# A change to a kernel

A Trainium2 kernel in raw Bass. Each change is traced through the code before it is run; then its result is given, and at the end why.

## The inputs

From the reference program:

~~~python
D_MODEL = 1024
BATCH = 1
SEQ = 256
DEPTH = 2
GRID_W = 64
CTX_LEN = 256
N_EVEN = (DEPTH + 1) // 2
N_ODD = DEPTH // 2
C_HYENA = D_MODEL // 2
C_NA = D_MODEL - C_HYENA
NA_HEAD_DIM = 32
NA_HEADS = C_NA // NA_HEAD_DIM
NA_WIN_R = 8
NA_WIN_C = 16
NA_QB = 16
NA_BAND = NA_QB + NA_WIN_C
HYENA_ORDER = 2
HYENA_SHORT = 3
HYENA_EMB = 33
HYENA_BANDS = (HYENA_EMB - 1) // 2
HYENA_FILTER_HID = 64
HYENA_FAST_DECAY = 0.3
HYENA_SLOW_DECAY = 1.5
HYENA_TARGET = 1e-2
F_GROUPS = 4
D_FF = 2816
N_EXPERTS = 8
TOP_K = 2
D_FF_EXPERT = 3584
N_MOD = 6
EPS = 1e-6
NEG_INF = -1e30
N_MIXERS = 2
N_RET = (DEPTH + 1) // 2
N_S5 = DEPTH // 2
RET_HEADS = 4
RET_DK = D_MODEL // RET_HEADS
RET_DV = 2 * RET_DK
RET_QK = RET_HEADS * RET_DK
RET_V = RET_HEADS * RET_DV
RET_PROJ = 2 * RET_QK + 2 * RET_V
RET_CHUNK = 128
ROPE_BASE = 10000.0
S5_GROUP = 16
S5_GROUPS = D_MODEL // S5_GROUP
S5_STATE = 64
DT_MIN = 1e-3
DT_MAX = 1e-1
CONV_W = 3
_drawn_inputs = setup_inputs
def setup_inputs(seed=0):
    out = dict(first_inputs(seed))
    for name, value in second_inputs(seed + 1).items():
        if name != "x":
            out[name + "_2"] = value
    return out
def setup_inputs(seed=0):
    import zlib
    import numpy as np
    out = dict(_drawn_inputs(seed))
    spreads = {}
    factors = {'hy_f_b1': 2.96,
     'hy_f_b2': 3.605,
     'na_rpb': 4.767,
     's5_lam_re_2': 64.0,
     's5_log_dt_2': 120.672,
     's5_b_re_2': 192.016,
     's5_b_im_2': 23.382,
     's5_c_re_2': 172.856,
     's5_c_im_2': 25.269,
     'ffn_conv_b_2': 5.171,
     'final_norm_g_2': 22.693,
     'hy_f_freq': 3.258,
     's5_lam_im_2': 5.511,
     'hy_short_b': 2.702,
     'b_router': 2.708}
    for name, (base, spread) in spreads.items():
        noise = np.random.default_rng([zlib.crc32(name.encode()), seed]).standard_normal(out[name].shape)
        drawn = base * np.exp(spread * noise) if base else spread * noise
        out[name] = __import__('jax').numpy.asarray(drawn.astype(out[name].dtype))
    for name, factor in factors.items():
        out[name] = (out[name] * factor).astype(out[name].dtype)
    return out
~~~

## The kernel

This version passes the check below. Parts that the changes do not touch are left out, as marked.

~~~python
import math
from contextlib import ExitStack
import numpy as np
import concourse.bass as bass
from concourse import mybir
F32 = mybir.dt.float32
F32R = mybir.dt.float32r
I32 = mybir.dt.int32
U32 = mybir.dt.uint32
ACT = mybir.ActivationFunctionType
ALU = mybir.AluOpType
AX = mybir.AxisListType
P = 128
D = 1024
KD = D // P
SEQ = 256
# ... lines 17 to 19 left out
BANK = 512
# ... lines 21 to 32 left out
FF = 2816
# ... lines 34 to 41 left out
S5_TILES = D // S5_GROUP * S5_STATE // P
RING = 7
# ... lines 44 to 50 left out
class Chain:
    def __init__(self, eng, own):
        self.eng, self.own, self.n = eng, own, {}
    def step(self, ins, sem=None):
        sem = sem or self.own
        self.n[sem.name] = self.n.get(sem.name, 0) + 1
        ins.then_inc(sem, 1)
        return sem, self.n[sem.name]
    def link(self, ins, sem=None):
        self.eng.wait_ge(*self.step(ins, sem))
class LoopChain:
    def __init__(self, eng, own, rnd, per):
        self.eng, self.own, self.rnd, self.per, self.n = eng, own, rnd, per, 0
    def link(self, ins):
        self.n += 1
        ins.then_inc(self.own, 1)
        self.eng.wait_ge(self.own, self.rnd * self.per + self.n)
class Stream:
# ... lines 69 to 71 left out
        self.first = {}
        for i, it in enumerate(items):
            self.first.setdefault(it[0], i)
    def need(self, pe, i):
        pe.wait_ge(self.landed[i % RING], 16 * (self.earlier[i % RING] + i // RING + 1))
    def wait_done(self, eng, i):
        eng.wait_ge(self.done, self.done_earlier + i + 1)
ADA_GROUPS = N_MOD * D // TILE
# ... lines 80 to 82 left out
    return (name, w[:, 256 * j:256 * (j + 1)], 8)
def half_tiles(name, w, col):
    return [(name, w[BANK * h:BANK * (h + 1), col:col + BANK], 4) for h in range(2)]
def row_tiles(name, w):
# ... lines 87 to 99 stand in the diff
        def sb(name, shape, dt=F32):
            return ctx.enter_context(nc.sbuf_tensor(name, shape, dt))
        sems = {}
        def sem(name):
            if name not in sems:
                sems[name] = ctx.enter_context(nc.semaphore(name))
            return sems[name]
# ... lines 107 to 118 left out
        landed = [sem(f"landed{i}") for i in range(RING)]
        sa = Stream(items, landed, sem("tiles_done"), [0] * RING, 0)
        moe_first = len(items)
        moe_tiles = moe_order()
        assert len(moe_tiles) % RING == 0
        wb = A["ada_w_2"]
        ri, wu, wd = A["ret_w_in_2"][0], A["ffn_w_up_2"], A["ffn_w_down_2"]
        def conv_ffn_tiles(layer):
            tiles = []
            for j in range(FF // 256):
                tiles += [col_tile(f"cf_up{layer}", wu[layer], FF // 256 + j), col_tile(f"cf_up{layer}", wu[layer], j)]
            return tiles + row_tiles(f"cf_down{layer}", wd[layer])
# ... lines 131 to 138 left out
        sbm = Stream(items, [sem(f"landed_b{i}") for i in range(RING)], sem("tiles_done"), [0] * RING, moe_first)
        ring = sb("ring", [P, RING, TILE])
        X = sb("X", [P, TT, D])
        H = sb("H", [P, TT, D])
        HT = sb("HT", [P, KD, SEQ])
        ad_at = nc.sbuf_base
        AD = sb("AD", [P, N_MOD * D])
        G = sb("G", [P, D])
# ... lines 147 to 149 left out
        ident = sb("ident", [P, P])
# ... lines 151 to 157 left out
        PS = [ctx.enter_context(nc.psum_tensor(f"bank{i}", [P, BANK], F32)) for i in range(8)]
# ... lines 159 to 167 left out
        def slot(i):
            return ring[:, i % RING, :]
        def cols_of(i, k):
            return slot(i).rearrange("p (k n) -> p k n", k=k)
        def bank(i, a=None):
            return PS[i][:, :] if a is None else PS[i][:, :].rearrange("p (a b) -> p a b", a=a)
# ... lines 174 to 193 left out
        def ada_part(i):
            return AD[:, D * i:D * (i + 1)]
        ZC = at(0, HY_CHUNKS, SEQ)
        ACX = at(0, D)
        GX = at(2 * D, D)
# ... lines 199 to 210 left out
        CX = at(8192, TT, D)
# ... lines 212 to 234 left out
        ADA_SLOTS, ADA_N = 3, N_MOD * D // BANK
        ADA_ACC = {1: at(10240, N_MOD * D), 2: at(16384, N_MOD * D), 3: at(16384, N_MOD * D)}
# ... lines 237 to 239 left out
        def ada_plan(first, last):
            tiles, begin = 3 * (FF // 256), RING - 1
            return {i: begin + (i - first) * (tiles - begin) // (last - first) for i in range(first, last)}
# ... lines 243 to 258 left out
        NARROW, WIDE, EXTRA = 64, P, 32
# ... lines 260 to 268 left out
        MHTH = [parts(f"hidden_high{i}", arena_at, 8192 + 512 * i, 4, P) for i in range(2)]
        MHTL = [parts(f"hidden_low{i}", arena_at, 9216 + 512 * i, 4, P) for i in range(2)]
        MHTN = [at(10240 + 256 * i, 2, P) for i in range(2)]
        MHTX = [at(10752 + P * i, P) for i in range(2)]
        XGF = at(11008, KD, NARROW)
        XGX = at(11520, KD, EXTRA)
        XGH = parts("tokens_high", ad_at, 0, KD, P)
        XGL = parts("tokens_low", ad_at, D, KD, P)
        PM, PMX = at(11776, TT, P), at(12032, TT, EXTRA)
# ... lines 278 to 280 left out
        YE, YEX = at(13632, D), at(14656, SEQ)
        GTN, GTX = at(14912, BANK), at(15424, SEQ)
        WR = at(15680, KD, EXPERTS)
        BR8 = at(15744, EXPERTS)
        IOTA, IOTAN, IOTAX, BEFORE = (at(15752 + P * i, P) for i in range(4))
        CUR = at(16264, 4)
# ... lines 287 to 293 stand in the diff
            return v if len(shape) == 1 else v.rearrange("p (a b) -> p a b", b=shape[1])
        LG, M8, IDXF, MASK = (in_ad(TT * E8 * i, TT, E8) for i in range(4))
        IDX = in_ad(TT * E8 * 4, TT, E8).bitcast(U32)
        OH = [in_ad(TT * E8 * (5 + i), TT, E8) for i in range(2)]
# ... lines 298 to 303 left out
        EID_R = in_ad(720 + 2 * TT * NEXT, COLS)
        NT = len(moe_tiles)
        HALVES = 2 * NT
        tile_at = {t: i for i, t in enumerate(moe_tiles)}
# ... lines 308 to 314 stand in the diff
            n_wide = eng.value_load(small_i[0:1, COLS + 1:COLS + 2], min_val=1, max_val=E8 - 1)
            with eng.Fori(0, n_narrow) as g:
                narrow(g)
# ... lines 318 to 320 left out
        def tile_landed(eng, g, i):
            j = moe_first + i
            eng.wait_ge(sa.landed[j % RING], g * (16 * NT // RING) + 16 * (j // RING + 1))
        def tile_wait(eng, g, i):
            eng.wait_ge(sem("tile_used"), g * NT + (RING + i + 1))
        def used_wait(eng, j, half):
            eng.wait_ge(sem("w_used"), j * HALVES + (USED_FREE + half + 1))
        def moe_load(act, e, i):
            kind, c, h = moe_tiles[i]
            if kind == "w2":
                src = A["moe_w2"][0].rearrange("e r n -> (e r) n")[bass.ds(e * FFE + (BANK * c + 256 * h), 256), :]
            else:
                src = A["moe_" + kind][0].rearrange("e r n -> (e r) n")[bass.ds(e * D + BANK * h, BANK), BANK * c:BANK * (c + 1)]
            j = moe_first + i
            act.dma_start(cols_of(j, 2 if kind == "w2" else 4), src.rearrange("(k p) n -> p k n", p=P)).then_inc(sa.landed[j % RING], 16)
# ... lines 336 to 343 left out
        def moe_tensor(pe):
# ... lines 345 to 354 left out
            pe.matmul(PS[4][:, 0:1], ident[:, :], ones[:, 0:1], start=True, stop=True).then_inc(sem("w_used"), USED_FREE)
            pe.matmul(PS[4][:, 1:2], ident[:, :], ones[:, 0:1], start=True, stop=True).then_inc(sem("tile_used"), RING)
            def gather():
# ... lines 358 to 361 left out
                mm.then_inc(sem("gather_done"), 1)
            def turn_gates():
                for i, pg in enumerate((PGW, PGN)):
                    for t in range(TT):
                        mm = pe.transpose(PS[3][:, SEQ * i + P * t:SEQ * i + P * t + P], pg[:, t, :], ident[:, :])
                mm.then_inc(sem("gate_turned"), 1)
            pe.wait_ge(sem("pick_ready"), 1)
            gather()
            turn_gates()
            for i in range(4):
# ... lines 372 to 430 stand in the diff
                        mm = pe.matmul(bank(4 + 2 * t + n), PGT[64 * n:64 * n + 64, 1, P * t:P * t + P], YE[64 * n:64 * n + 64, 0:BANK],
                                       start=True, stop=True)
                mm.then_inc(sem("scattered"), 1)
            def wide(g, j):
                def product(kind, c, q, b):
                    half = half_of(kind, c, q)
                    w_high, w_low = WH[half % SPLIT], WL[half % SPLIT]
                    pe.wait_ge(sem("w_lo"), j * HALVES + (half + 1))
                    for m in range(2):
                        if kind == "w2":
                            high, low, k, n = MHTH[c % 2], MHTL[c % 2], q, m
                            first, last = c == 0 and q == 0, c == MOE_CHUNKS - 1 and q == 3
                        else:
                            high, low, k, n = XGH, XGL, 2 * q + m, 0
                            first, last = k == 0, k == KD - 1
                        cols = slice(BANK * m, BANK * m + BANK)
                        o = bank(b + n)
                        pe.matmul(o, low[:, k, :], w_high[:, cols], start=first, stop=False)
# ... lines 449 to 471 stand in the diff
                        mm = pe.matmul(PS[1][:, 32 * k:32 * k + 32], H[:, t, P * k:P * k + P], PMX[:, t, :], start=t == 0, stop=t == TT - 1)
                mm.then_inc(sem("extra_gathered"), 1)
# ... lines 474 to 511 stand in the diff
                        mm = pe.matmul(bank(4 + 2 * t + n), PGT[:, 0, P * t:P * t + P], YE[:, BANK * n:BANK * n + BANK],
                                       start=True, stop=False)
                for odd in range(2):
# ... lines 515 to 525 left out
            pe.matmul(PS[2][:, 0:1], ident[:, :], ones[:, 0:1], start=True, stop=True).then_inc(sem("moe_done"), 1)
            pe.wait_ge(sem("moe_added"), 1)
        def moe_scalar(act, ch):
# ... lines 529 to 531 left out
            def tokens_high():
                for i in range(2):
                    act.activation(XGF[:, 4 * i:4 * i + 4, :], bank(i, 4)[:, :, 0:NARROW], ACT.Copy)
                for i in range(2):
                    ins = act.activation(XGH[:, 4 * i:4 * i + 4, :], bank(i, 4), ACT.Copy)
                ins.then_inc(sem("xg_high"), 1)
            act.wait_ge(sem("route_ready"), 4)
            first = act.value_load(small_i[0:1, 0:1], min_val=0, max_val=EXPERTS - 1)
            sa.wait_done(act, moe_first - 1)
            for i in range(AHEAD):
                moe_load(act, first, i)
            act.wait_ge(sem("gather_done"), 1)
            tokens_high()
            def experts_of(g):
                return [act.value_load(small_i[0:1, bass.ds(g + i, 1)], min_val=0, max_val=EXPERTS - 1) for i in range(2)]
            def load_ahead(g, now, after, i):
                tile_wait(act, g, i + AHEAD - RING)
# ... lines 549 to 561 stand in the diff
                        act.activation(MS[c % 2][:, 0:SEQ], PS[c % 2][:, 0:SEQ], ACT.Silu).then_inc(sem("moe_silu"), 1)
# ... lines 563 to 578 stand in the diff
                    for q in range(first, last):
                        half = half_of(kind, c, q)
                        i = half // 2
                        if half % 2 == 0:
                            tile_landed(act, g, i)
                            load_ahead(g, now, after, i)
                        used_wait(act, j, half - SPLIT)
# ... lines 586 to 628 stand in the diff
            act.activation(GT1[:, 0, :], M8[:, 0, :], ACT.Copy).then_inc(sem("ring_free"), 1)
        def moe_vector(dve, ch):
            link = ch.link
# ... lines 632 to 673 left out
            for total, kind in ((SUM0, KIND0), (SUM1, KIND1)):
                link(dve.tensor_tensor_scan(total, ones[:, 0:CAND], kind, 0.0, ALU.mult, ALU.add))
# ... lines 676 to 700 left out
            def pick(lk, col):
# ... lines 702 to 704 left out
                for t in range(TT):
# ... lines 706 to 710 left out
                    ins = dve.tensor_scalar(PM[:, t, :], IOTA, where, None, ALU.is_equal)
                ins.then_inc(sem("pick_ready"), 1)
            def tokens_low():
                dve.tensor_tensor(out=XGL[:, 0:4, :], in0=bank(0, 4), in1=XGH[:, 0:4, :], op=ALU.subtract)
                dve.tensor_tensor(out=XGL[:, 4:8, :], in0=bank(1, 4), in1=XGH[:, 4:8, :], op=ALU.subtract).then_inc(sem("xg_low"), 1)
            pick(link, slice(0, 1))
            dve.wait_ge(sem("xg_high"), 1)
            tokens_low()
            def add_scattered():
                for t in range(TT):
                    for n in range(2):
                        x = X[:, t, BANK * n:BANK * n + BANK]
                        ins = dve.tensor_tensor(out=x, in0=x, in1=bank(4 + 2 * t + n), op=ALU.add)
                return ins
            def begin_round(g):
                dve.wait_ge(sem("scattered"), g + 1)
                add_scattered().then_inc(sem("x_added"), 1)
                dve.wait_ge(sem("gate_turned"), g + 1)
                dve.tensor_copy(PGT, bank(3, 2)).then_inc(sem("pgt_ready"), 1)
# ... lines 730 to 733 left out
            def narrow(g):
                begin_round(g)
                for c in range(MOE_CHUNKS):
                    tile_wait(dve, g, tile_at["w3", c, 1])
                    dve.wait_ge(sem("moe_silu"), g * MOE_CHUNKS + (c + 1))
                    m = MS[c % 2][:, 0:SEQ]
                    dve.tensor_tensor(out=m, in0=m, in1=PS[2 + c % 2][:, 0:SEQ], op=ALU.mult).then_inc(sem("moe_hid"), 1)
                    if c == 3:
                        next_pick(g)
                dve.wait_ge(sem("xg_high"), g + 2)
                tokens_low()
                tile_wait(dve, g, NT - 1)
                dve.tensor_tensor(out=YE[:, 0:BANK], in0=bank(4), in1=GTN, op=ALU.mult).then_inc(sem("ye_ready"), 1)
                dve.wait_ge(sem("x_added"), g + 1)
            def wide(g, j):
                def split(kind, c, first=0, last=4):
                    for q in range(first, last):
                        half = half_of(kind, c, q)
                        i = moe_first + half // 2
                        dve.wait_ge(sem("w_high"), j * HALVES + (half + 1))
                        dve.tensor_tensor(out=WL[half % SPLIT][:, :], in0=slot(i)[:, HALF * (half % 2):HALF * (half % 2) + HALF],
                                          in1=WH[half % SPLIT][:, :], op=ALU.subtract).then_inc(sem("w_lo"), 1)
                def hidden_low(c):
                    dve.wait_ge(sem("hid_high"), j * MOE_CHUNKS + (c + 1))
                    dve.tensor_tensor(out=MHTL[c % 2][:, :, :], in0=bank(7, 4), in1=MHTH[c % 2][:, :, :], op=ALU.subtract)\
                        .then_inc(sem("hid_low"), 1)
                dve.wait_ge(sem("extra_gathered"), 2 * j + 2)
# ... lines 761 to 791 stand in the diff
                for n in range(2):
                    c = slice(BANK * n, BANK * n + BANK)
                    ins = dve.tensor_tensor(out=YE[:, c], in0=bank(4 + n), in1=ada_part(5)[:, c], op=ALU.mult)
                tile_wait(dve, g, NT - 1)
                ins = dve.tensor_tensor(out=YEX, in0=PS[6][:, 0:SEQ], in1=GTX, op=ALU.mult)
                ins.then_inc(sem("ye_ready"), 1)
                dve.wait_ge(sem("x_added"), g + 1)
# ... lines 799 to 829 left out
        SV = at(17408, 2, SEQ)
        SW = [at(o, 2, SEQ) for o in (19136, 19648, 16384, 16896)]
# ... lines 832 to 903 left out
        def ret_turn_evac(act, ch, h):
            for t in range(TT):
                act.wait_ge(sem("ret_turned"), 2 * h + t + 1)
                ch.step(act.activation(OTT[:, 4 * h:4 * h + 4, P * t:P * t + P], bank(4 + t, 4), ACT.Copy), sem("ott_ready"))
# ... lines 908 to 917 left out
        def s5_vector(dve, ch, tt, ts, stt, to_period, gain_of, scale_shift, turn_evac, ada_evac):
# ... lines 919 to 953 left out
            for j in range(S5_TILES):
# ... lines 955 to 966 left out
                for s in range(2):
                    ins = dve.tensor_tensor_scan(SW[j % 4][:, s, :], mag[:, j:j + 1].to_broadcast([P, SEQ]), SV[:, s, :], 0.0,
                                                 ALU.mult, ALU.add)
                ins.then_inc(sem("s5_w"), 1)
# ... lines 971 to 976 left out
            for t in range(TT):
                for n in range(2):
# ... lines 979 to 981 left out
                    tt(GLT, GLT, AD[:, 2 * D + BANK * n:2 * D + BANK * n + BANK], ALU.mult)
# ... lines 983 to 985 left out
        def _(sp):
            def load(st, i, after=None):
                if i >= RING:
                    st.wait_done(sp, i - RING)
                name, src, k = st.items[i]
                sp.dma_start(slot(i).rearrange("p (k n) -> p k n", k=k),
                             src.rearrange("(k p) n -> p k n", p=P)).then_inc(st.landed[i % RING], 16)
# ... lines 993 to 999 left out
            def load_with_ada(st, i, base, plan, x_count):
                load(st, i)
                halves = [k for k, after in plan.items() if after == i - base]
                if halves and i - base == RING - 1:
# ... lines 1004 to 1025 left out
        def _(pool):
# ... lines 1027 to 1030 left out
            pool.dma_start(ident[:, :], A["t_ident"]).then_inc(sem("ident_landed"), 16)
# ... lines 1032 to 1076 left out
        def _(pe):
            def turn(name):
                i = TURN[name]
                for t in range(TT):
                    pe.wait_ge(sem("norm_h"), 2 * i + t + 1)
                    for half in range(2):
                        for q in range(4):
                            k = 4 * half + q
                            mm = pe.transpose(PS[2 * t + half][:, P * q:P * q + P], H[:, t, P * k:P * k + P], ident[:, :])
# ... lines 1086 to 1109 left out
            def columns(st, i, b, src):
                w = cols_of(i, 8)
# ... lines 1112 to 1116 left out
            def rows_out(st, name, lhs, tiles, wait=None):
                base = st.first[name]
                for j in range(tiles):
# ... lines 1120 to 1123 left out
                    w = cols_of(i, 2)
                    for t in range(TT):
                        for k in range(2):
                            for n in range(2):
                                mm = pe.matmul(bank(4 + 2 * t + n), lhs(2 * j + k)[:, P * t:P * t + P], w[:, k, BANK * n:BANK * n + BANK],
                                               start=j + k == 0, stop=j == tiles - 1 and k == 1)
                        if j == tiles - 1 and t == 0:
# ... lines 1131 to 1214 left out
            for h in range(2):
                sa.need(pe, base + h)
                w = cols_of(base + h, 4)
# ... lines 1218 to 1223 left out
            for o in range(2):
# ... lines 1225 to 1229 left out
                for t in range(TT):
                    for c in range(4):
                        mm = pe.transpose(PS[t][:, P * c:P * c + P], ZC[:, c, P * t:P * t + P], ident[:, :])
# ... lines 1233 to 1263 left out
            for it in range(NA):
# ... lines 1265 to 1272 left out
                for kc in range(4):
                    mm = pe.transpose(PS[2 + it % 2][:, P * kc:P * kc + P], NP[it % 2][:, P * kc:P * kc + P], ident[:, :])
# ... lines 1275 to 1280 left out
            for t in range(TT):
                pe.wait_ge(sem("na_norm"), t + 1)
                for k in range(4):
                    mm = pe.transpose(PS[6 + t][:, P * k:P * k + P], NO[:, t, P * k:P * k + P], ident[:, :])
# ... lines 1285 to 1330 left out
            for n in range(8):
                if n >= 2:
                    pe.wait_ge(sem("vg_ready"), 2 * (n - 1))
                for h in range(2):
                    i = base + 2 * n + h
                    sbm.need(pe, i)
                    w = cols_of(i, 4)
# ... lines 1338 to 1353 left out
            def ret_turn(h):
                pe.wait_ge(sem("ret_gated"), 2 * (h + 1))
                for t in range(TT):
                    if h >= 1:
                        pe.wait_ge(sem("ott_ready"), 2 * (h - 1) + t + 1)
                    for q in range(4):
                        mm = pe.transpose(PS[4 + t][:, P * q:P * q + P], SG[:, t, h, P * q:P * q + P], ident[:, :])
# ... lines 1361 to 1427 left out
        def _(act):
            ch = Chain(act, sem("act_chain"))
            def input_stats(x, landed, scratch, deviation):
                act.wait_ge(sem(landed), 16)
                for t in range(TT):
                    ch.link(act.activation(scratch[:, t, :], x[:, t, :], ACT.Square, accum_out=ss[:, t:t + 1]))
                    ch.step(act.activation(deviation[:, t:t + 1], ss[:, t:t + 1], ACT.Sqrt, scale=1.0 / D, bias=eps), sem("norm_std"))
            def mod_evac(g, first):
                act.wait_ge(sem("mod_spread"), g + 1)
                for j in range(2):
                    ch.step(act.activation(first[:, BANK * j:BANK * (j + 1)], bank(j), ACT.Copy), sem("mod_act"))
            def norm_stats(x, count=None, addition=None):
                ch.step(act.activation(ss[:, 2:3], eps, ACT.Sqrt))
                for t in range(TT):
                    if addition is not None and t == 0:
                        act.wait_ge(sem("x_part"), 3 * addition + 2)
                    elif count is not None:
                        act.wait_ge(sem("x_ready"), count)
                    ch.link(act.activation(H[:, t, :], x[:, t, :], ACT.Square, accum_out=ss[:, t:t + 1]))
                    ch.step(act.activation(std[:, t:t + 1], ss[:, t:t + 1], ACT.Sqrt, scale=1.0 / D, bias=eps), sem("norm_std"))
            def turn_evac(name, dst):
                i = TURN[name]
                for t in range(TT):
                    act.wait_ge(sem("norm_turned"), 4 * i + 2 * t + 1)
                    ch.step(act.activation(dst[:, 0:4, P * t:P * t + P], bank(2 * t, 4), ACT.Copy), sem("ht_act"))
            def ada_evac(a):
                for n in range(1, ADA_N, 2):
                    act.wait_ge(sem("ada_summed"), ADA_N * (a - 1) + n + 1)
                    ch.step(act.activation(AD[:, BANK * n:BANK * (n + 1)], bank(n % 4), ACT.Copy), sem("ada_odd"))
            def gated_ffn(st, up, hid_base, conv=None):
                base = st.first[up]
                for j in range(FF // 256):
# ... lines 1460 to 1463 left out
                    if conv is None:
                        ch.step(act.activation(SIL[j % 2], bank(b, 2), ACT.Silu), sem("silu_done"))
                    else:
# ... lines 1467 to 1471 left out
                        ch.step(act.activation(SIL[j % 2], GC[j % 2], ACT.Silu), sem("silu_done"))
# ... lines 1473 to 1481 left out
            ch.step(act.activation(csil, vec[:, 0:24], ACT.Silu), sem("c_silu"))
# ... lines 1483 to 1493 left out
            for i in range(4):
                act.wait_ge(sem("ks_done"), i + 1)
                ch.step(act.activation(KS[:, 0, i, :], bank(4 + i), ACT.Copy), sem("ks_ready"))
            turn_evac("hy", HT)
            for i in range(4, 8):
                act.wait_ge(sem("ks_done"), i + 1)
                ch.step(act.activation(KS[:, 1, i % 4, :], bank(i), ACT.Copy), sem("ks_ready"))
# ... lines 1501 to 1511 left out
            for j in range(2):
                sa.wait_done(act, base + j)
                for m in range(2):
                    src = PS[4 + j][:, SEQ * m:SEQ * m + SEQ].rearrange("p (r c) -> p r c", c=GRID_W)
                    dst = QT[:, 2 * j + m, :].rearrange("p (r c) -> p r c", c=GRID_W)[:, :, ::-1]
                    ins = act.activation(dst, src, ACT.Copy)
                ch.step(ins, sem("qkv_ready"))
            base = sa.first["k_in"]
            for j in range(2):
                sa.wait_done(act, base + j)
                for s, dst in enumerate((KT, KCT)):
                    ch.step(act.activation(dst[:, 2 * j:2 * j + 2, :], bank((6 if j == 0 else 0) + s, 2), ACT.Copy), sem("qkv_ready"))
            sa.wait_done(act, sa.first["v_in"] + 1)
            for s in range(4):
                ch.step(act.activation((V if s < 2 else VC)[:, s % 2, :], bank(2 + s), ACT.Copy), sem("qkv_ready"))
            for o in range(2):
                for t in range(TT):
                    act.wait_ge(sem("hy_turned"), 2 * o + t + 1)
                    ch.step(act.activation(VT[:, t, :], bank(t), ACT.Copy), sem("hy_vt"))
            def context_scores(it):
# ... lines 1532 to 1534 left out
                ch.step(act.activation(NS[it % 2][:, SEQ:2 * SEQ], PS[it % 2][:, SEQ:2 * SEQ], ACT.Copy, scale=HEAD_DIM ** -0.5), sem("na_ctx"))
            context_scores(0)
            for it in range(TT * HEADS):
# ... lines 1538 to 1547 left out
                ch.step(act.activation(NPT[it % 2], bank(2 + it % 2, 4), ACT.Copy), sem("na_pt"))
            mod_evac(2, ada_part(2))
            for t in range(TT):
                act.wait_ge(sem("na_o_turned"), t + 1)
                for k in range(4):
                    src = PS[6 + t][:, P * k:P * k + P].rearrange("p (r c) -> p r c", c=GRID_W)
                    dst = YT[:, 4 + k, P * t:P * t + P].rearrange("p (r c) -> p r c", c=GRID_W)[:, :, ::-1]
                    ins = act.activation(dst, src, ACT.Copy)
                ch.step(ins, sem("yt_na"))
# ... lines 1557 to 1563 left out
            for i in range(0, 8, 2):
                act.wait_ge(sem("four_feat"), i + 1)
                ch.step(act.activation(FAB[:, i // 4, i % 4, :], bank(i), ACT.Copy), sem("four_ab_act"))
            for f in range(4):
                act.wait_ge(sem("four_feat"), f + 9)
                ch.step(act.activation(FYT[:, 2 * f:2 * f + 2, :], bank(f, 2), ACT.Copy), sem("four_ab_act"))
# ... lines 1570 to 1582 left out
            for n in range(8):
                sbm.wait_done(act, base + 2 * n + 1)
                for t in range(TT):
                    dst = (RV if n < 4 else SG)[:, t, n % 4, :]
                    ch.step(act.activation(dst, bank(2 + 2 * (n % 2) + t), ACT.Copy if n < 4 else ACT.Silu), sem("vg_ready"))
# ... lines 1588 to 1606 left out
            for j in range(4):
                sbm.wait_done(act, base + j)
                ch.step(act.activation(UT[:, 2 * j:2 * j + 2, :], bank(4 + j, 2), ACT.Copy), sem("s5_u"))
# ... lines 1610 to 1627 left out
        def _(dve):
# ... lines 1629 to 1707 left out
            def gated_ffn(st, up, hid_base, conv=None, ada={}):
                base = st.first[up]
                for j in range(FF // 256):
                    b = 2 * (j % 2)
                    for i, after in ada.items():
                        if 2 * j - 2 < after - (RING - 1) <= 2 * j:
# ... lines 1714 to 1726 left out
                for i, after in ada.items():
                    if after - (RING - 1) > 2 * (FF // 256) - 2:
# ... lines 1729 to 1735 left out
            for i in range(2):
                link(dve.tensor_reduce(pick_row[:, i:i + 1], ident[:, :].rearrange("p (q r) -> p r q", r=32)[:, i, :], AX.X, ALU.add))
# ... lines 1738 to 1979 left out
~~~

## The check

Each version is built for the chip and then run in the instruction-level simulator with its race detector on. The run must end, and the outputs must be finite and agree with the reference within bounds. A version can fail by a data race, a semaphore race, a deadlock, NaN or inf, wrong values, a read of memory that it has not written, or a refusal by the build. The simulator fills memory that was never written with NaN and refuses most reads of bytes that still belong to an earlier tile.

## Change 1, to the kernel above

~~~diff
--- before.py
+++ after.py
@@ -87,13 +87,14 @@
     rows = TILE * P // w.shape[1]
     return [(name, w[rows * j:rows * (j + 1), :], rows // P) for j in range(w.shape[0] // rows)]
 MOE_CHUNKS = FFE // BANK
-MOE_STEPS = MOE_CHUNKS + 2
+MOE_STEPS = MOE_CHUNKS + 1
 def moe_order():
     order = []
     for c in range(MOE_STEPS):
-        for name, chunk in (("w1", c), ("w2", c - 2), ("w3", c)):
-            if 0 <= chunk < MOE_CHUNKS:
-                order += [(name, chunk, 0), (name, chunk, 1)]
+        if c < MOE_CHUNKS:
+            order += [(name, c, h) for h in range(2) for name in ("w1", "w3")]
+        if c >= 1:
+            order += [("w2", c - 1, 0), ("w2", c - 1, 1)]
     return order
 def build(nc, A, out):
     with ExitStack() as ctx:
@@ -287,7 +288,7 @@
         PW = at(16268, 6, TT)
         hidden = HT[:, :, :].rearrange("p a b -> p (a b)")
         MS = [hidden[:, BANK * i:BANK * (i + 1)] for i in range(2)]
-        MSX = [hidden[:, D + P * i:D + P * (i + 1)] for i in range(2)]
+        MSX = [hidden[:, D + SEQ * i:D + SEQ * (i + 1)] for i in range(2)]
         def in_ad(off, *shape):
             n = int(np.prod(shape))
             v = AD[:, 4 * D + off:4 * D + off + n]
@@ -308,7 +309,7 @@
         USED_FREE = SPLIT
         def half_of(kind, c, q):
             return 2 * tile_at[kind, c, 0] + q
-        AHEAD = 4
+        AHEAD = 3
         def all_rounds(eng, narrow, wide):
             eng.wait_ge(sem("route_ready"), 4)
             n_narrow = eng.value_load(small_i[0:1, COLS:COLS + 1], min_val=1, max_val=E8 - 1)
@@ -372,59 +373,52 @@
                 mm = pe.matmul(bank(4 + i), PGT[:, 0, 0:P], H[:, 0, 0:BANK], start=True, stop=True)
             mm.then_inc(sem("scattered"), 1)
             def narrow(g):
+                def turn_hidden(c):
+                    if c == 0:
+                        pe.wait_ge(sem("x_added"), g + 1)
+                    else:
+                        pe.wait_ge(sem("hid_turned"), g * MOE_CHUNKS + c)
+                    pe.wait_ge(sem("moe_hid"), g * MOE_CHUNKS + (c + 1))
+                    for b in range(2):
+                        o = SEQ * (c % 2) + P * b
+                        mm = pe.transpose(PS[7][:, o:o + P], MS[c % 2][:, P * b:P * b + P], ident[:, :])
+                    mm.then_inc(sem("moe_turned"), 1)
                 pe.wait_ge(sem("xg_low"), g + 1)
                 for c in range(MOE_STEPS):
                     if c < MOE_CHUNKS:
                         if c >= 2:
-                            pe.wait_ge(sem("moe_silu"), g * MOE_CHUNKS + (c - 1))
+                            pe.wait_ge(sem("moe_hid"), g * MOE_CHUNKS + (c - 1))
                         for h in range(2):
-                            i = tile_at["w1", c, h]
-                            tile_landed(pe, g, i)
-                            w = cols_of(moe_first + i, 4)
-                            for k in range(4):
-                                for n in range(2):
-                                    mm = pe.matmul(PS[c % 2][64 * n:64 * n + 64, 0:SEQ], XGF[:, 4 * h + k, :], w[:, k, SEQ * n:SEQ * n + SEQ],
-                                                   start=h + k == 0, stop=h == 1 and k == 3)
-                            mm.then_inc(sem("tile_used"), 1)
+                            for kind, b in (("w1", c % 2), ("w3", 2 + c % 2)):
+                                if c == 1 and h == 0 and kind == "w3":
+                                    pe.wait_ge(sem("pgt_ready"), g + 1)
+                                i = tile_at[kind, c, h]
+                                tile_landed(pe, g, i)
+                                w = cols_of(moe_first + i, 4)
+                                for k in range(4):
+                                    for n in range(2):
+                                        mm = pe.matmul(PS[b][64 * n:64 * n + 64, 0:SEQ], XGF[:, 4 * h + k, :], w[:, k, SEQ * n:SEQ * n + SEQ],
+                                                       start=h + k == 0, stop=h == 1 and k == 3)
+                                mm.then_inc(sem("tile_used"), 1)
+                            if h == 0 and c >= 1:
+                                turn_hidden(c - 1)
                     if c == MOE_CHUNKS:
-                        pe.wait_ge(sem("moe_silu"), g * MOE_CHUNKS + MOE_CHUNKS)
+                        turn_hidden(c - 1)
                         pe.wait_ge(sem("pick_ready"), g + 2)
                         gather()
-                    if 1 <= c <= MOE_CHUNKS:
-                        if c == 1:
-                            pe.wait_ge(sem("x_added"), g + 1)
-                        else:
-                            pe.wait_ge(sem("hid_turned"), g * MOE_CHUNKS + (c - 1))
-                        pe.wait_ge(sem("moe_hid"), g * MOE_CHUNKS + c)
-                        for b in range(2):
-                            o = SEQ * ((c - 1) % 2) + P * b
-                            mm = pe.transpose(PS[7][:, o:o + P], MS[(c - 1) % 2][:, P * b:P * b + P], ident[:, :])
-                        mm.then_inc(sem("moe_turned"), 1)
-                    if c >= 2:
-                        pe.wait_ge(sem("hid_turned"), g * MOE_CHUNKS + (c - 1))
+                    if c >= 1:
+                        pe.wait_ge(sem("hid_turned"), g * MOE_CHUNKS + c)
                         for h in range(2):
-                            i = tile_at["w2", c - 2, h]
+                            i = tile_at["w2", c - 1, h]
                             tile_landed(pe, g, i)
                             w = cols_of(moe_first + i, 2)
                             for b in range(2):
                                 for n in range(2):
-                                    mm = pe.matmul(PS[4][64 * n:64 * n + 64, :], MHTN[c % 2][:, b, 64 * h:64 * h + 64], w[:, b, BANK * n:BANK * n + BANK],
-                                                   start=c == 2 and h + b == 0, stop=c == MOE_STEPS - 1 and h + b == 2)
+                                    mm = pe.matmul(PS[4][64 * n:64 * n + 64, :], MHTN[(c - 1) % 2][:, b, 64 * h:64 * h + 64], w[:, b, BANK * n:BANK * n + BANK],
+                                                   start=c == 1 and h + b == 0, stop=c == MOE_CHUNKS and h + b == 2)
                             mm.then_inc(sem("tile_used"), 1)
-                    if c == MOE_STEPS - 1:
+                    if c == MOE_CHUNKS:
                         turn_gates()
-                    if c < MOE_CHUNKS:
-                        if c == 1:
-                            pe.wait_ge(sem("pgt_ready"), g + 1)
-                        for h in range(2):
-                            i = tile_at["w3", c, h]
-                            tile_landed(pe, g, i)
-                            w = cols_of(moe_first + i, 4)
-                            for k in range(4):
-                                for n in range(2):
-                                    mm = pe.matmul(PS[2 + c % 2][64 * n:64 * n + 64, 0:SEQ], XGF[:, 4 * h + k, :], w[:, k, SEQ * n:SEQ * n + SEQ],
-                                                   start=h + k == 0, stop=h == 1 and k == 3)
-                            mm.then_inc(sem("tile_used"), 1)
                 pe.wait_ge(sem("ye_ready"), g + 1)
                 for t in range(TT):
                     for n in range(2):
@@ -449,23 +443,30 @@
                         pe.matmul(o, high[:, k, :], w_high[:, cols], start=False, stop=False)
                         mm = pe.matmul(o, high[:, k, :], w_low[:, cols], start=False, stop=last)
                     mm.then_inc(sem("w_used"), 1)
-                def extra(kind, c, h, b):
-                    w = cols_of(moe_first + tile_at[kind, c, h], 2 if kind == "w2" else 4)
-                    for k in range(2 if kind == "w2" else 4):
+                def extra_up(c, h):
+                    w = [cols_of(moe_first + tile_at[kind, c, h], 4) for kind in ("w1", "w3")]
+                    for k in range(4):
                         for n in range(4):
-                            if kind == "w2":
-                                q = 2 * h + k
-                                mm = pe.matmul(PS[b][32 * n:32 * n + 32, 0:SEQ], MHTX[c % 2][:, 32 * q:32 * q + 32], w[:, k, SEQ * n:SEQ * n + SEQ],
-                                               start=c + q == 0, stop=c == MOE_CHUNKS - 1 and q == 3)
-                            else:
-                                mm = pe.matmul(PS[b][32 * n:32 * n + 32, 0:P], XGX[:, 4 * h + k, :], w[:, k, P * n:P * n + P],
-                                               start=h + k == 0, stop=h == 1 and k == 3)
+                            mm = pe.matmul(PS[1][32 * n:32 * n + 32, 0:SEQ], XGX[:, 4 * h + k, :], w[n // 2][:, k, SEQ * (n % 2):SEQ * (n % 2) + SEQ],
+                                           start=h + k == 0, stop=h == 1 and k == 3)
+                    mm.then_inc(sem("tile_used"), 2)
+                def extra_down(c, h):
+                    w = cols_of(moe_first + tile_at["w2", c, h], 2)
+                    for k in range(2):
+                        o = 64 * k + 32 * h
+                        for n in range(4):
+                            mm = pe.matmul(PS[6][32 * n:32 * n + 32, 0:SEQ], MHTX[c % 2][:, o:o + 32], w[:, k, SEQ * n:SEQ * n + SEQ],
+                                           start=c + h + k == 0, stop=c == MOE_CHUNKS - 1 and h + k == 2)
                     mm.then_inc(sem("tile_used"), 1)
-                def tiles(kind, c, b, bx):
-                    for h in range(2):
-                        product(kind, c, 2 * h, b)
-                        product(kind, c, 2 * h + 1, b)
-                        extra(kind, c, h, bx)
+                def turn_hidden(c):
+                    if c == 0:
+                        pe.wait_ge(sem("x_added"), g + 1)
+                        pe.wait_ge(sem("pgt_ready"), g + 1)
+                    for q in range(4):
+                        pe.transpose(PS[7][:, P * q:P * q + P], MS[c % 2][:, P * q:P * q + P], ident[:, :])
+                    for b in range(2):
+                        mm = pe.transpose(PS[3][:, P + 64 * b:P + 64 * b + 64], MSX[c % 2][0:64, P * b:P * b + P], ident[0:64, 0:64])
+                    mm.then_inc(sem("moe_turned"), 1)
                 pe.wait_ge(sem("xg_low"), g + 1)
                 for k in range(KD):
                     for t in range(TT):
@@ -474,38 +475,31 @@
                 for t in range(TT):
                     mm = pe.transpose(PS[3][:, SEQ + P * t:SEQ + P * t + P], PGX[:, t, :], ident[:, :])
                 mm.then_inc(sem("extra_gathered"), 1)
-                pe.wait_ge(sem("extra_x"), j + 1)
                 for c in range(MOE_STEPS):
+                    if c >= 1:
+                        pe.wait_ge(sem("moe_hid"), g * MOE_CHUNKS + c)
                     if c < MOE_CHUNKS:
-                        if c:
-                            pe.wait_ge(sem("moe_silu"), g * MOE_CHUNKS + c)
-                        tiles("w1", c, 0, 1)
+                        for h in range(2):
+                            for kind, b in (("w1", 0), ("w3", 2)):
+                                product(kind, c, 2 * h, b)
+                                product(kind, c, 2 * h + 1, b)
+                            if c + h == 0:
+                                pe.wait_ge(sem("extra_x"), j + 1)
+                            extra_up(c, h)
+                            if h == 0 and c >= 1:
+                                turn_hidden(c - 1)
                     if c == MOE_CHUNKS:
-                        pe.wait_ge(sem("moe_silu"), g * MOE_CHUNKS + MOE_CHUNKS)
+                        turn_hidden(c - 1)
                         pe.wait_ge(sem("pick_ready"), g + 2)
                         gather()
-                    if 1 <= c <= MOE_CHUNKS:
-                        if c == 1:
-                            pe.wait_ge(sem("x_added"), g + 1)
-                        else:
-                            pe.wait_ge(sem("hid_low"), j * MOE_CHUNKS + (c - 1))
-                        pe.wait_ge(sem("moe_hid"), g * MOE_CHUNKS + c)
-                        pe.transpose(PS[3][:, P:2 * P], MSX[(c - 1) % 2], ident[:, :])
-                        for q in range(4):
-                            mm = pe.transpose(PS[7][:, P * q:P * q + P], MS[(c - 1) % 2][:, P * q:P * q + P], ident[:, :])
-                        mm.then_inc(sem("moe_turned"), 1)
-                    if c >= 2:
-                        if c == MOE_STEPS - 1:
-                            pe.wait_ge(sem("hid_low"), j * MOE_CHUNKS + MOE_CHUNKS)
+                    if c >= 1:
+                        pe.wait_ge(sem("hid_low"), j * MOE_CHUNKS + c)
+                        if c == MOE_CHUNKS:
                             turn_gates()
-                        pe.wait_ge(sem("hid_low"), j * MOE_CHUNKS + (c - 1))
-                        tiles("w2", c - 2, 4, 6)
-                    if c < MOE_CHUNKS:
-                        if c == 0:
-                            pe.wait_ge(sem("pgt_ready"), g + 1)
-                        elif c == 1:
-                            pe.wait_ge(sem("hid_high"), j * MOE_CHUNKS + c)
-                        tiles("w3", c, 2, 3)
+                        for h in range(2):
+                            product("w2", c - 1, 2 * h, 4)
+                            product("w2", c - 1, 2 * h + 1, 4)
+                            extra_down(c - 1, h)
                 pe.wait_ge(sem("ye_ready"), g + 1)
                 for t in range(TT):
                     for n in range(2):
@@ -549,13 +543,22 @@
                 moe_load(act, now if i + AHEAD < NT else after, (i + AHEAD) % NT)
             def narrow(g):
                 now, after = experts_of(g)
+                def loads(first, used):
+                    for i in range(first, min(used + RING - AHEAD + 1, NT)):
+                        load_ahead(g, now, after, i)
+                    return max(first, used + RING - AHEAD + 1)
                 i = 0
                 for c in range(MOE_STEPS):
-                    until = tile_at["w1", c, 1] if c < MOE_CHUNKS else tile_at["w3", MOE_CHUNKS - 1, 1]
-                    while i <= until + RING - AHEAD:
-                        load_ahead(g, now, after, i)
-                        i += 1
+                    i = loads(i, tile_at["w3", c, 0] if c < MOE_CHUNKS else tile_at["w2", MOE_CHUNKS - 2, 1])
+                    if c >= 1:
+                        act.wait_ge(sem("moe_turned"), g * MOE_CHUNKS + c)
+                        if c >= 3:
+                            tile_wait(act, g, tile_at["w2", c - 3, 1])
+                        o = SEQ * ((c - 1) % 2)
+                        act.activation(MHTN[(c - 1) % 2], PS[7][:, o:o + SEQ].rearrange("p (b n) -> p b n", b=2), ACT.Copy)\
+                            .then_inc(sem("hid_turned"), 1)
                     if c < MOE_CHUNKS:
+                        i = loads(i, tile_at["w1", c, 1])
                         tile_wait(act, g, tile_at["w1", c, 1])
                         if c >= 2:
                             act.wait_ge(sem("moe_turned"), g * MOE_CHUNKS + (c - 1))
@@ -563,16 +566,7 @@
                     if c == MOE_CHUNKS:
                         act.wait_ge(sem("gather_done"), g + 2)
                         tokens_high()
-                    if 1 <= c <= MOE_CHUNKS:
-                        act.wait_ge(sem("moe_turned"), g * MOE_CHUNKS + c)
-                        if c >= 3:
-                            tile_wait(act, g, tile_at["w2", c - 3, 1])
-                        o = SEQ * ((c - 1) % 2)
-                        act.activation(MHTN[(c - 1) % 2], PS[7][:, o:o + SEQ].rearrange("p (b n) -> p b n", b=2), ACT.Copy)\
-                            .then_inc(sem("hid_turned"), 1)
-                while i < NT:
-                    load_ahead(g, now, after, i)
-                    i += 1
+                loads(i, NT - 1)
             def wide(g, j):
                 now, after = experts_of(g)
                 def split(kind, c, first=0, last=4):
@@ -586,43 +580,37 @@
                         act.activation(WH[half % SPLIT][:, :], slot(moe_first + i)[:, HALF * (half % 2):HALF * (half % 2) + HALF], ACT.Copy)\
                             .then_inc(sem("w_high"), 1)
                 def silu(c):
-                    if c < MOE_CHUNKS:
-                        used_wait(act, j, half_of("w1", c, 3))
-                        if c >= 2:
-                            act.wait_ge(sem("moe_turned"), g * MOE_CHUNKS + (c - 1))
-                        ins = act.activation(MS[c % 2], bank(0), ACT.Silu)
-                        tile_wait(act, g, tile_at["w1", c, 1])
-                        ins = act.activation(MSX[c % 2], PS[1][:, 0:P], ACT.Silu)
-                        ins.then_inc(sem("moe_silu"), 1)
+                    used_wait(act, j, half_of("w1", c, 3))
+                    if c >= 2:
+                        act.wait_ge(sem("moe_turned"), g * MOE_CHUNKS + (c - 1))
+                    act.activation(MS[c % 2], bank(0), ACT.Silu)
+                    tile_wait(act, g, tile_at["w3", c, 1])
+                    act.activation(MSX[c % 2][0:64, :], PS[1][0:64, 0:SEQ], ACT.Silu).then_inc(sem("moe_silu"), 1)
                 def hidden_high(c):
-                    if 1 <= c <= MOE_CHUNKS:
-                        act.wait_ge(sem("moe_turned"), g * MOE_CHUNKS + c)
-                        if c >= 3:
-                            used_wait(act, j, half_of("w2", c - 3, 3))
-                            tile_wait(act, g, tile_at["w2", c - 3, 1])
-                        act.activation(MHTX[(c - 1) % 2], PS[3][:, P:2 * P], ACT.Copy)
-                        act.activation(MHTH[(c - 1) % 2][:, :, :], bank(7, 4), ACT.Copy).then_inc(sem("hid_high"), 1)
+                    act.wait_ge(sem("moe_turned"), g * MOE_CHUNKS + (c + 1))
+                    if c >= 2:
+                        used_wait(act, j, half_of("w2", c - 2, 3))
+                        tile_wait(act, g, tile_at["w2", c - 2, 1])
+                    act.activation(MHTX[c % 2], PS[3][:, P:2 * P], ACT.Copy)
+                    act.activation(MHTH[c % 2][:, :, :], bank(7, 4), ACT.Copy).then_inc(sem("hid_high"), 1)
                 act.wait_ge(sem("extra_gathered"), 2 * j + 1)
                 act.activation(XGX, PS[1][:, 0:SEQ].rearrange("p (k n) -> p k n", k=KD), ACT.Copy).then_inc(sem("extra_x"), 1)
                 for c in range(MOE_STEPS):
                     if c < MOE_CHUNKS:
-                        split("w1", c)
-                    if c >= 2:
-                        split("w2", c - 2)
-                        if c == MOE_CHUNKS:
-                            used_wait(act, j, half_of("w3", MOE_CHUNKS - 1, 3))
-                            act.wait_ge(sem("gather_done"), g + 2)
-                            tokens_high()
+                        split("w1", c, 0, 2)
+                        split("w3", c, 0, 2)
+                        split("w1", c, 2, 4)
+                    if c >= 1:
+                        hidden_high(c - 1)
+                    if c < MOE_CHUNKS:
+                        split("w3", c, 2, 4)
+                    if c >= 1:
+                        split("w2", c - 1)
+                    if c < MOE_CHUNKS:
                         silu(c)
-                        hidden_high(c)
-                    if c == 1:
-                        split("w3", c, 0, 2)
-                        hidden_high(c)
-                        split("w3", c, 2, 4)
-                    elif c < MOE_CHUNKS:
-                        split("w3", c)
-                    if c < 2:
-                        silu(c)
+                    else:
+                        act.wait_ge(sem("gather_done"), g + 2)
+                        tokens_high()
             rounds = all_rounds(act, narrow, wide)
             for i in range(AHEAD):
                 tile_landed(act, rounds, i)
@@ -761,31 +749,28 @@
                 dve.tensor_copy(PGTX, PS[3][:, SEQ:2 * SEQ])
                 for c in range(MOE_STEPS):
                     if c < MOE_CHUNKS:
-                        split("w1", c)
-                    if c == 0:
-                        begin_round(g)
-                    if 1 <= c <= MOE_CHUNKS:
-                        used_wait(dve, j, half_of("w3", c - 1, 3))
-                        dve.wait_ge(sem("moe_silu"), g * MOE_CHUNKS + c)
-                        m = MS[(c - 1) % 2]
-                        ins = dve.tensor_tensor(out=m, in0=m, in1=bank(2), op=ALU.mult)
-                        tile_wait(dve, g, tile_at["w3", c - 1, 1])
-                        m = MSX[(c - 1) % 2]
-                        ins = dve.tensor_tensor(out=m, in0=m, in1=PS[3][:, 0:P], op=ALU.mult)
-                        ins.then_inc(sem("moe_hid"), 1)
-                    if c >= 2:
-                        split("w2", c - 2)
-                        if c == MOE_CHUNKS:
-                            dve.wait_ge(sem("xg_high"), g + 2)
-                            tokens_low()
-                        if c <= MOE_CHUNKS:
-                            hidden_low(c - 1)
-                    if c == 1:
+                        split("w1", c, 0, 2)
                         split("w3", c, 0, 2)
-                        hidden_low(0)
+                        if c == 0:
+                            begin_round(g)
+                        split("w1", c, 2, 4)
+                    if c >= 1:
+                        hidden_low(c - 1)
+                    if c < MOE_CHUNKS:
                         split("w3", c, 2, 4)
-                    elif c < MOE_CHUNKS:
-                        split("w3", c)
+                    if c >= 1:
+                        split("w2", c - 1)
+                    if c < MOE_CHUNKS:
+                        used_wait(dve, j, half_of("w3", c, 3))
+                        dve.wait_ge(sem("moe_silu"), g * MOE_CHUNKS + (c + 1))
+                        m = MS[c % 2]
+                        dve.tensor_tensor(out=m, in0=m, in1=bank(2), op=ALU.mult)
+                        tile_wait(dve, g, tile_at["w3", c, 1])
+                        m = MSX[c % 2][0:64, :]
+                        dve.tensor_tensor(out=m, in0=m, in1=PS[1][64:128, 0:SEQ], op=ALU.mult).then_inc(sem("moe_hid"), 1)
+                    else:
+                        dve.wait_ge(sem("xg_high"), g + 2)
+                        tokens_low()
                     if c == 3:
                         next_pick(g)
                 used_wait(dve, j, HALVES - 1)
~~~

### Trace

Step 1. The hunks in order.
- `MOE_STEPS` becomes `MOE_CHUNKS + 1`. `moe_order` interleaves w1 and w3 by half, then places w2 of the chunk before.
- `MSX` grows to SEQ columns per buffer, inside HT.
- `AHEAD` goes from 4 to 3. `half_of` stands beside it as unchanged context.
- PE narrow: paired w1/w3 tiles on banks 0 to 3, `turn_hidden` on bank 7, w2 on bank 4.
- PE wide: `extra_up` on bank 1 with `tile_used` +2, `extra_down` on bank 6, `turn_hidden` on banks 7 and 3, products interleaved.
- ACT narrow: a `loads` helper, with `MHTN` copied earlier.
- ACT wide: splits of w1 and w3 alternate by two, and `silu` and `hidden_high` are re-indexed.
- DVE wide: the same split order, and the products use banks 2 and 1.

Step 2. Tile order by hand. FFE is 3584 and BANK 512, so there are 7 chunks and 8 steps.
- c=0 gives w1(0,0)=0, w3(0,0)=1, w1(0,1)=2, w3(0,1)=3.
- c=1 gives w1(1,0)=4, w3(1,0)=5, w1(1,1)=6, w3(1,1)=7, w2(0,0)=8, w2(0,1)=9.
- c=6 gives 34 to 37, with w2(5) at 38 and 39. c=7 gives w2(6) at 40 and 41.
NT is 42, and `assert len(moe_tiles) % RING == 0` holds.

Step 3. `MSX` reaches column 1024+512=1536 of HT's 2048, and `MS` ends at 1024. They do not overlap, so space closes.

Step 4. Narrow loads on ACT: does a load wait on something PE cannot reach? At c=0, `loads(0, 1)` runs i=0..5. i=5 needs tile 1 used and loads tile 8. Tiles 0 to 2 were loaded ahead and tile 3 comes from i=0, so PE can run tiles 0 to 3. `loads(6, 2)` runs i=6, which waits for tile 2, and silu then waits for the same tile. At c=1, `loads(7, 5)` runs i=7..9. i=9 needs tile 5, which PE issues before `turn_hidden(0)`; only `pgt_ready` stands before it, and that belongs to DVE's `begin_round`. At the end, `loads(i, NT - 1)` reaches i=41, waiting for tile 37. Each i from 0 to 41 is loaded once, so narrow's loading closes.

Step 5. Narrow hidden path. Silu of c≥2 waits `moe_turned` c-1, so `MS[c % 2]` has been read. PE's w1 into bank c%2 waits `moe_hid` c-1, which follows both the silu of c-2 and DVE's read of bank 2+c%2. `MHTN[(c-1) % 2]` waits the w2 tile of c-3. Bank 7 is rewritten by the transposes only after `x_added` for c=0 and after `hid_turned` for c≥1. These close.

Step 6. Wide: which ring tile does each half name? The line is `return 2 * tile_at[kind, c, 0] + q`, with q in 0..3. It assumes that a kind's two tiles are neighbours. For w2 they still are (8 and 9). For w1 and w3 they are now two apart. In chunk 0:
- w1 q=0,1 gives halves 0,1, tile 0, as intended.
- w3 q=0,1 gives halves 2,3, tile 1, as intended.
- w1 q=2,3 gives halves 2,3, tile 1, but w1(0,1) is tile 2.
- w3 q=2,3 gives halves 4,5, tile 2, but w3(0,1) is tile 3.
Could a changed line correct this? The hunk prints `half_of` unchanged, and ACT, DVE and PE all use it. The fault stands. `n_wide` is declared with `min_val=1`, so a wide round is expected to run.

Step 7. ACT in the first wide round, c=0. `split("w1", c, 0, 2)`: half 0 loads tile 3. `split("w3", c, 0, 2)`: half 2 has i=1, and `load_ahead(g, now, after, 1)` starts a DMA of tile 4 into its slot. `split("w1", c, 2, 4)`: half 2 again has i=1, so `tile_landed` passes at once, `tile_wait` for tile -3 is unchanged and passes, and `moe_load` issues tile 4 a second time to the same slot. Is the first DMA waited for in between? ACT's waits there are on `w_used`, `tile_used` and tile 1's `landed`, and no wait on tile 4's `landed` is printed. The Trainium skill's DMA page says two DMAs through one engine or queue are not ordered, and only the full completion count orders them. Two writes to the same SBUF bytes are therefore unordered: a data race.

Step 8. WH in that same repeated trip. `used_wait(act, j, half - SPLIT)` with half=2 asks `w_used >= j * HALVES + 3`, because USED_FREE equals SPLIT. The initial increment is SPLIT, so this is the same threshold as the first half 2 met. The first half 2 of w3 is read by PE as the third product, whose increment brings the count to SPLIT+3. Reaching 3 does not show that this read has ended. ACT then writes `WH[2 % SPLIT]` again, while PE's matmul and DVE's `WL` subtraction may still read it. This is a second unordered write, and half 3 repeats it.

Step 9. How far would it run past the races? The `load_ahead` indices for chunk 0 are 0,1,1,2, loading tiles 3,4,4,5; i=3 never comes, so tile 6 is never loaded in this round. At c=1, `split("w3", 1, 2, 4)` has half 12, i=6, and `tile_landed` waits for `landed` of tile 6's slot at this round's count. Nothing supplies it, so ACT stops there for ever. This hang lies one chunk after the double load.

Step 10. Values. PE's `product("w1", 0, 2, 0)` multiplies `XGH[:, 4:6]` by weights split from tile 1, which is w3's first half. Sums would be wrong, but the outputs are never compared after Step 9.

Step 11. Semaphores. `landed` of tile 4's slot gets two +16 from unordered DMAs, so the wait for tile 4 in c=1 can be met by a mixture. That wait comes after the double issue.

Step 12. New operands in wide. `PS[1][64:128, 0:SEQ]` with `MSX[0:64]` has one PSUM input and one SBUF input, which is within the one-PSUM-tensor rule of the Trainium skill's PSUM page. `extra_up` writes bank 1 partitions in 32-row groups, w1 in 0:64 and w3 in 64:128, matching silu and the multiply. `XGX` is read after `extra_x`. Transposes of 64 partitions use `ident[0:64, 0:64]`. These close.

Step 13. Weighing. Narrow rounds trace clean. In the first wide round the stale `half_of` first makes ACT issue tile 4's load twice with no wait on tile 4's `landed` between, then overwrite WH against PE's reads. Both come before the certain hang in chunk 1 and before any comparison of values. The forecast is a data race, with a deadlock the next most likely report.

Verdict before the run: it fails with a data race (chance of passing: 3 in 100).

### Result

The version failed with a data race.

~~~text
RaceCondition: Single-core race (core 0)
WRITE(ring) without proper synchronization with prior op WRITE(ring) that updates landed4 to 672, but this WRITE only waited on landed4 >= 656. Both are SDMA packets (numbered per (queue, engine) ring, over the whole run, in the order their producers registered them): prior is packets on HWDGE queue of Activation (qActDynamicHW) engines 0,1,2,3,4,5,6,7,8,9,10,11,12,13,14,15 (#224 on engine 0); current is packets on HWDGE queue of Activation (qActDynamicHW) engines 0,1,2,3,4,5,6,7,8,9,10,11,12,13,14,15 (#225 on engine 0): same ring (engine 0), but no packet from #224 up to (not including) #225  [cut]
Prior Instruction I-7739 : ACT DMACopy out=[dt.float32@ring_set+8192:[[14336, 128], [512, 4], [1, 512]], R64[Activation_bcreg0_lo:Activation_bcreg0_hi]] in=[dt.float32@in_moe_w1_set:R[Activation_tmp_7737][[3584, 128], [458752, 4], [1, 512]], R64[Activation_bcreg0_lo:Activation_bcreg0_hi]] queue=qActDynamicHW mode=Copy oob_is_err=True cce_op=AluOpType.bypass single_packet=False ant_dge_precooked=True  update:S[landed4]+=16
Current Instruction I-7750 : ACT DMACopy wait:S[tile_used]>=R[Activation_tmp_7730] out=[dt.float32@ring_set+8192:[[14336, 128], [512, 4], [1, 512]], R64[Activation_bcreg0_lo:Activation_bcreg0_hi]] in=[dt.float32@in_moe_w1_set:R[Activation_tmp_7737][[3584, 128], [458752, 4], [1, 512]], R64[Activation_bcreg0_lo:Activation_bcreg0_hi]] queue=qActDynamicHW mode=Copy oob_is_err=True cce_op=AluOpType.bypass single_packet=False ant_dge_precooked=True  update:S[landed4]+=16
~~~

## Trying a fix

Step 7 found this fault, resting on Step 6's `half_of`. Both WRITE(ring) lines are ACT copies from `in_moe_w1_set` to ring offset 8192; the current one waited only for `landed4` 656, not the prior's 672. A repair must locate each half through its own tile.

~~~diff
--- before.py
+++ after.py
@@ -309,5 +309,5 @@
         USED_FREE = SPLIT
         def half_of(kind, c, q):
-            return 2 * tile_at[kind, c, 0] + q
+            return 2 * tile_at[kind, c, q // 2] + q % 2
         AHEAD = 3
         def all_rounds(eng, narrow, wide):
~~~

ACT, DVE and PE all visit the halves as 0 to 83 in each wide round under the new mapping, so each tile is loaded once and the `w_high`, `w_lo` and `w_used` counts match. `load_ahead` at tile i waits for tile i-4, which PE reaches in that order, including the +2 of `extra_up`. No buffer grows. The risk is a second fault in the wide paths that the race hid, or in a left-out use of `half_of`; the printed ones trace clean. Chance of passing: 85 in 100.

The patched version passed the check.

The run confirms that the one-line mapping removes the data race and that the wide rounds end with values in bounds, in the simulator; the patched version was not run on a chip. The patch cures the fault: each half names its own tile, so no load is repeated or missing. It adds no wait and gives up nothing of the change. The new tile order and `AHEAD = 3` stay, and no other printed place needs mending.

## Why change 1 failed

The rule, from the Trainium skill's DMA page: only the full completion count orders two DMAs' writes, not a shared queue. Before Change 1 a kind's two tiles were adjacent in `moe_order`, which made `half_of` true and each load single. The code shows harm on a chip too: wrong weights are multiplied, and ACT would wait for ever for tile 6, which that round never loads (not run).

The trace in hindsight. The forecast was right, by the real cause. Step 6 decided it, and Step 7 named the exact pair: tile 4, issued twice by ACT.

Step 4 is false in "At the end, `loads(i, NT - 1)` reaches i=41". The c=7 call has used=39 and bound min(44, 42), so it already runs i=41. It returns 44, and the last call loads nothing. The conclusion that each i runs once stands.

The overwrite of `WH` in Step 8, the hang in Step 9, the wrong weights in Step 10 and the mixed count in Step 11 come from the same formula. The run stopped at the race, so none of them was seen, and the patched version has none of them. Its pass supports the narrow and operand checks of Steps 4, 5 and 12 in the simulator only.

To carry over. When a change reorders a tile list, check each helper that computes a tile's index from a neighbour's position, such as `tile_at[kind, c, 0] + q`, and list the loads that the new indices issue, looking for one repeated and one missing.
